# A change to a kernel

A Trainium2 kernel in raw Bass. Each change is traced through the code before it is run; then its result is given, and at the end why.

## The inputs

From the reference program:

~~~python
D_MODEL = 1024
BATCH = 1
SEQ = 256
DEPTH = 1
ATT_HEADS = 16
ATT_KV_HEADS = 2
ATT_HEAD_DIM = 64
WINDOW = 128
ROPE_DIM = ATT_HEAD_DIM // 4
ROPE_THETA = 500000.0
ML_HEADS = 8
ML_QK_DIM = 64
ML_V_DIM = 128
ML_CHUNK = 64
GATE_CAP = 15.0
PEER_HEADS = 8
PEER_KEY_DIM = 128
N_KEYS = 128
N_EXPERTS = N_KEYS * N_KEYS
PEER_TOPK = 16
PEER_TOKEN_BLOCK = 128
EPS = 1e-6
ATT_Q_W = ATT_HEADS * ATT_HEAD_DIM
ATT_KV_W = ATT_KV_HEADS * ATT_HEAD_DIM
ML_QK_W = ML_HEADS * ML_QK_DIM
ML_V_W = ML_HEADS * ML_V_DIM
IN_SPLITS = (ATT_Q_W, ATT_KV_W, ATT_KV_W, ML_QK_W, ML_QK_W, ML_V_W, ML_HEADS, ML_HEADS, ML_V_W, D_MODEL, D_MODEL)
IN_WIDTH = ATT_Q_W + 2 * ATT_KV_W + 2 * ML_QK_W + 2 * ML_V_W + 2 * ML_HEADS + 2 * D_MODEL
SB_HEADS = 8
SB_HEAD_DIM = 64
SB_WIDTH = SB_HEADS * SB_HEAD_DIM
Q_BLOCK = 128
HG_HEADS = 4
HG_KEY_DIM = 128
HG_VAL_DIM = 128
HG_KEY_WIDTH = HG_HEADS * HG_KEY_DIM
HG_WIDTH = HG_HEADS * HG_VAL_DIM
HG_CHUNK = 64
MIX_WIDTH = SB_WIDTH + HG_WIDTH
def setup_inputs(seed=0):
    out = dict(first_inputs(seed))
    for name, value in second_inputs(seed + 1).items():
        if name != "x":
            out[name + "_2"] = value
    return out
def setup_inputs(seed=0):
    import zlib
    import numpy as np
    out = dict(_drawn_inputs(seed))
    spreads = {}
    factors = {'ml_i_bias': 8.0,
     'q_norm_gain': 6.15,
     'k_norm_gain': 6.124,
     'attn_sinks': 28.399,
     'ml_out_norm_gain': 3.222,
     'norm1_g_2': 4.511,
     'q_norm_g_2': 25.824,
     'k_norm_g_2': 27.954,
     'lb_table_2': 3.214,
     'hg_norm_g_2': 8.0,
     'norm2_g_2': 13.508}
    for name, (base, spread) in spreads.items():
        noise = np.random.default_rng([zlib.crc32(name.encode()), seed]).standard_normal(out[name].shape)
        drawn = base * np.exp(spread * noise) if base else spread * noise
        out[name] = __import__('jax').numpy.asarray(drawn.astype(out[name].dtype))
    for name, factor in factors.items():
        out[name] = (out[name] * factor).astype(out[name].dtype)
    return out
~~~

## The kernel

This version passes the check below. Parts that the changes do not touch are left out, as marked.

~~~python
from contextlib import ExitStack
import numpy as np
import concourse.bass as bass
from concourse import mybir
F32 = mybir.dt.float32
R32 = mybir.dt.float32r
U32 = mybir.dt.uint32
I32 = mybir.dt.int32
ALU = mybir.AluOpType
ACT = mybir.ActivationFunctionType
AX = mybir.AxisListType.X
P = 128
S = 256
NB = S // P
D = 1024
KT = D // P
# ... lines 17 to 22 left out
MH, MQ, MV = 8, 64, 128
# ... lines 24 to 42 left out
ATT_GROUPS = ((0, 0, 8), (0, 8, 8), (1, 0, 4), (1, 4, 4), (1, 8, 4), (1, 12, 4))
NATT = len(ATT_GROUPS)
PROBS = 8 * (P + 1)
ABANK = (3, 0, 1, 2)
SCORES = (4, 6, 4, 4, 4, 4, 4, 4)
OUT_BANK = ((1, 2), (3, 0))
TURN_BANK = ((6, 7), (4, 5))
HEAD_BANK = (1, 2)
KEPT_BANK = ({"hf": 0, "hq": 1, "hv": 1}, {"hv": 1, "hf": 0, "hq": 3})
LEVEL_BANK = (0, 3)
READ_BANK = (0, 7)
SQUARE_BANK = (1, 6)
XBANK = (6, 7, 3, 2)
SBANK = (3, 1, 2, 0)
SBW = SH * SD
HGW = HH * HV
FF = -(-8 * D // (3 * 256)) * 256
W2N = 3 * SBW + 2 * HH * HK + 2 * HGW + 2 * D
CW = 512
LB = 3
PICKS = NB * PH * TOPK
ARENA_ROWS = 5
NS = ARENA_ROWS + 1 + 6
AGAIN = (0, 1, 2, 3, 11, 4, 5, 6, 7, 8, 9, 10)
PLACE = [p if p < NS - 1 else AGAIN[(p - NS + 1) % NS] for p in range(PICKS)]
EARLY_PICKS = 4
KEPT = 3
# ... lines 70 to 72 left out
KEPT_ORDER = (("hf", "hq", "hv"), ("hv", "hf", "hq"))
# ... lines 74 to 78 left out
HALF = CW // 2
SLOTS = 2
KU = KT // 2
TURNED_HM, TURNED_X2, TURNED_X3, TURNED_X4 = 4, 8, 14, 26
HI_HM, HI_X2, HI_X3, HI_X4 = 8, 16, 28, 44
LOW_HM, LOW_X3, LOW_X4 = 8, 16, 32
# ... lines 85 to 90 left out
def build(nc, a, out):
    ctx = ExitStack()
    with ctx:
# ... lines 94 to 96 left out
        def sem(name):
            if name not in made:
                made[name] = ctx.enter_context(nc.semaphore(name))
            return made[name]
# ... lines 101 to 103 left out
        ring = sb("ring", [P, SLOTS, KT, CW])
        w_hi = sb("w_hi", [P, 2, KT, HALF], R32)
        w_lo = sb("w_lo", [P, 2, KT, HALF], R32)
        xres = sb("xres", [P, NB, D])
        with ExitStack() as shared:
            xn = shared.enter_context(nc.sbuf_tensor("xn", [P, NB, D], F32))
        hT_lo = sb("hT_lo", [P, KT, S], R32)
        with ExitStack() as shared:
            x3t = shared.enter_context(nc.sbuf_tensor("x3t", [P, KT, S], F32))
        hT_hi = sb("hT_hi", [P, KT, S], R32)
# ... lines 114 to 116 left out
        ps = ctx.enter_context(nc.psum_tensor("ps", [P, 8, 512], F32))
# ... lines 118 to 133 left out
        ones = sb("ones", [P, P])
# ... lines 135 to 150 left out
        ms = sb("ms", [P, NB])
        rr = sb("rr", [P, NB])
        ssq = sb("ssq", [P, NB, 4])
# ... lines 154 to 159 left out
        mo = one.take(NB, MH * MV)
# ... lines 161 to 191 left out
        def probs_of(k):
            b, _, n = ATT_GROUPS[k]
# ... lines 194 to 220 left out
        diag_r = Area(20992).take(NB, P)
# ... lines 222 to 261 left out
        sqj = at(18432, NB, 4, S)
# ... lines 263 to 265 left out
        mixT2_hi = at(10240, KT, S, dt=R32)
        mixT2_lo = at(12288, KT, S, dt=R32)
# ... lines 268 to 304 left out
            return max([q for q in range(p) if PLACE[q] == PLACE[p]], default=None)
        def gelu_steps(g):
            return (4, 4, 4, 4) if g < NB * PH - 1 else (2, 2) + (1,) * 12
        block = ctx.enter_context(nc.Block())
        def wview(w):
            return w.rearrange("(t p) n -> p t n", p=P)
        w1 = wview(a["w_in"])
        chunks = []
        halves = []
        def add_split(name, *views):
# ... lines 315 to 321 stand in the diff
                return
            add_split(name, *[w[:, :, c0 + g * HALF:c0 + (g + 1) * HALF] for g in range(2)])
        add_split("kv", w1[:, :, AK0:MQ0])
        for nm, c0, c1 in (("aq", AQ0, AK0), ("mq", MQ0, MK0), ("mk", MK0, MV0), ("mv", MV0, MI0), ("mo", MO0, GA0), ("gates", GA0, W1N)):
            for c in range(c0, c1, CW):
                add_columns(nm, w1, c)
        NW1 = len(chunks)
        WIDE1 = len([nm for nm, _ in chunks if nm in WIDE])
        for nm in ("w_branch_attn", "w_branch_mlstm", "w_out"):
            for c in range(2):
                add_columns(nm, wview(a[nm]), c * CW)
        NML = NW1 + 2
        NO1 = NML + 2
        v = wview(a["peer_w_query"])
        NQUERY = len(chunks)
        for c in range(2):
            add_columns("query", v, c * CW)
        NPEER = len(chunks)
        w2 = wview(a["w_in_2"])
        w2_order = (("qk", 0), ("qk", 1), ("v", 2), ("hg", 6), ("g2", 9), ("g2", 10), ("g2", 7), ("g2", 8))
# ... lines 342 to 347 stand in the diff
        NOUT = len(chunks)
        v = wview(a["w_out_2"])
        for c in range(2):
            add_columns("out_2", v, c * CW)
        NFFN = len(chunks)
        fg, fu = wview(a["w_ffn_gate_2"]), wview(a["w_ffn_up_2"])
        fd = wview(a["w_ffn_down_2"])
        NFF = FF // S
        def downs(c):
            if c >= NFF - 2:
# ... lines 358 to 363 left out
        ffn_chunk = [n for n in range(NFFN, len(chunks)) if chunks[n][0] == "gate_up"]
        unit = {half: 2 * u for u, half in enumerate(half for half in halves if chunks[half[0]][0] != "query")}
        ffn_halves = [half for half in halves if half[0] >= NFFN]
        down_half = [half for half in ffn_halves if chunks[half[0]][0] == "down"]
        ffn_unit = [unit[n, 0] for n in ffn_chunk]
        FLAT = ("down", "branch_sb", "branch_hg") + WIDE
        early = unit[NPEER, 0] // 2 % 2
# ... lines 371 to 373 left out
        kept_q = [rows_w[:, i, :].rearrange("p (t c) -> p t c", c=HALF) for i in (5 - early, 7 - early)]
        RAW_SLOTS = [q for q, (where, i) in enumerate(PLACES) if where == "ring" and i < 4]
        SPLIT_SLOTS = [q for q, (where, i) in enumerate(PLACES) if where == "ring" and i >= 4]
# ... lines 377 to 380 left out
        for n, (nm, views) in enumerate(chunks):
# ... lines 382 to 386 left out
        def raw_half(n, g):
            half = ring[:, n % SLOTS, :, :].rearrange("p t c -> p (t c)")
            if n == 0:
                return half[:, 0:KT * (HALF + 2 * MH)].rearrange("p (t c) -> p t c", c=HALF + 2 * MH)
            half = half[:, g * KT * HALF:(g + 1) * KT * HALF]
            return half.rearrange("p (t c) -> p t c", c=HALF)
        def split_units(n, g):
            cols = HALF if chunks[n][0] in FLAT else chunks[n][1][g].shape[2] + (2 * MH if n == 0 else 0)
            return [(unit[n, g] + v, slice(v * KU, (v + 1) * KU), cols) for v in range(2)]
        THIRD, LAST = unit[NQUERY - 1, 0], unit[NQUERY - 1, 1]
        def hi_of(n, u):
            if THIRD <= u < LAST + 2:
                return w_hi[:, THIRD // 2 % 2] if u >= LAST else third_hi
            return w_hi[:, u // 2 % 2] if n else first_hi
        def lo_of(n, u):
            if THIRD <= u < LAST + 2:
                return w_lo[:, THIRD // 2 % 2] if u >= LAST else third_lo
            return w_lo[:, u // 2 % 2] if n else first_lo
        def upper_parts(act, n, g, first=0, last=2):
            for u, t, cols in split_units(n, g)[first:last]:
                if n == 0 and t.start == 0:
                    act.wait_ge(sem("unit_loaded"), 16)
                else:
                    act.wait_ge(slot_sem(n, g), loads[n, g])
                if n == 0 and t.start == 0:
                    act.wait_ge(sem("gate_cols"), 16)
                if LAST <= u < LAST + 2:
                    act.wait_ge(sem("unit_used"), u - 5)
                elif u >= 4 and not THIRD <= u < LAST:
                    act.wait_ge(sem("unit_used"), u - 3)
                act.activation(hi_of(n, u)[:, t, 0:cols], raw_half(n, g)[:, t, 0:cols], ACT.Copy).then_inc(sem("hi_ready"), 1)
        def lower_parts(pool, n, g, first=0, last=2):
            for u, t, cols in split_units(n, g)[first:last]:
                pool.wait_ge(sem("hi_ready"), u + 1)
                pool.tensor_tensor(lo_of(n, u)[:, t, 0:cols], raw_half(n, g)[:, t, 0:cols], hi_of(n, u)[:, t, 0:cols].bitcast(F32),
                                   ALU.subtract).then_inc(sem("lo_ready"), 1)
        def halves_of(first, last):
            return [(n, g) for n in range(first, last) for g in range(len(chunks[n][1]))]
# ... lines 425 to 442 left out
        NLEV = len(LEVELS)
# ... lines 444 to 458 left out
        def _(sp):
            for b in range(NB):
                sp.dma_start(xres[:, b, :], a["x"][b * P:(b + 1) * P, :]).then_inc(sem(f"x_loaded{b}"), 16)
            for n, (nm, views) in enumerate(chunks):
# ... lines 463 to 467 left out
                if n == NO1:
                    sp.wait_ge(sem("in_turned"), TURNED_HM + 4)
                    sp.dma_start(n2row, a["n2row"]).then_inc(sem("sk_loaded"), 16)
                    sp.dma_start(kept_w[1], w2[:, :, 3 * CW:4 * CW]).then_inc(sem("kept_loaded"), 16)
# ... lines 472 to 475 left out
                for g, v in enumerate(views):
                    m = n - SLOTS
                    if m >= 0 and chunks[m][0] != "query":
                        for half in ((g,) if len(chunks[m][1]) == 2 else (0,)):
                            sp.wait_ge(sem("lo_ready"), unit[m, half] + 2)
# ... lines 481 to 492 left out
                    if (n, g) == (NQUERY + 1, 1):
                        sp.wait_ge(sem("unit_used"), unit[NO1, 1] + 2)
                        for e in range(2):
                            sp.dma_start(kept_q[e], w2[:, :, 5 * CW + e * HALF:5 * CW + (e + 1) * HALF]).then_inc(sem("kept_loaded"), 16)
                    sp.dma_start(to, v).then_inc(slot_sem(n, g), 16)
                    if (n, g) == (NQUERY, 0):
                        sp.wait_ge(sem("unit_used"), unit[NO1 - 1, 1] + 2)
                        sp.dma_start(kept_w[2], w2[:, :, 4 * CW:5 * CW]).then_inc(sem("kept_loaded"), 16)
# ... lines 501 to 504 left out
            for b in range(NB):
                for e in range(2):
                    es = slice(e * CW, (e + 1) * CW)
                    sp.wait_ge(sem("x5_ready"), 2 * b + e + 1)
                    sp.dma_start(out[b * P:(b + 1) * P, es], xres[:, b, es]).then_inc(sem("stored"), 16)
            sp.wait_ge(sem("stored"), NB * 2 * 16)
        @block.gpsimd
        def _(pool):
# ... lines 513 to 572 left out
            for g in range(NB * PH):
# ... lines 574 to 577 left out
                for k in range(TOPK):
# ... lines 579 to 581 left out
                    elif p == 0:
                        pool.wait_ge(sem("unit_used"), LAST)
                    elif p == 1:
                        pool.wait_ge(sem("unit_used"), LAST + 2)
                    elif p == 3:
                        pool.wait_ge(sem("x_sq"), 4 * NB)
# ... lines 588 to 599 left out
        def _(pe):
# ... lines 601 to 609 left out
            def split_half(n, g, tok, bank, x_hi=hT_hi, x_lo=hT_lo, mixed=None, fresh=None):
                for u, ts, cols in split_units(n, g):
                    pe.wait_ge(sem("lo_ready"), u + 1)
                    hi, lo = hi_of(n, u), lo_of(n, u)
                    for t in range(ts.start, ts.stop):
                        if mixed is not None and t % 2 == 0:
                            pe.wait_ge(sem("mixed"), mixed + t // 2 + 1)
                        if fresh is not None:
                            pe.wait_ge(sem("in_low"), fresh + max(t + 1, 2))
                        for j in range(2):
                            js = slice(j * P, (j + 1) * P)
                            if tok:
                                to = bank[:, j * cols:(j + 1) * cols] if n else ps[:, 2 + j, 0:cols]
                                x_h, x_l = x_hi[:, t, js], x_lo[:, t, js]
                                parts = ((x_h, hi[:, t, 0:cols]), (x_h, lo[:, t, 0:cols]), (x_l, hi[:, t, 0:cols]))
                            else:
                                to = bank[:, j * S:(j + 1) * S]
                                parts = ((hi[:, t, js], x_hi[:, t, :]), (hi[:, t, js], x_lo[:, t, :]), (lo[:, t, js], x_hi[:, t, :]))
                            for e, (still, moving) in enumerate(parts):
                                ins = pe.matmul(to, still, moving, start=(t == 0 and (j == 0 or n == 0) and e == 0), stop=(t == KT - 1 and e == 2),
                                                skip_group_check=True)
                    ins.then_inc(sem("unit_used"), 1)
            banks = [None, None]
            def split_wide(n, g, evac, first, apart=0, fresh=None):
                for u, ts, _ in split_units(n, g):
                    pe.wait_ge(sem("lo_ready"), u + 1)
                    if fresh is not None:
                        pe.wait_ge(sem("in_low"), fresh)
                    hi, lo = [w[:, u // 2 % 2].rearrange("p a c -> p (a c)").rearrange("p (t c) -> p t c", c=CW) for w in (w_hi, w_lo)]
                    for j in range(2):
                        js = slice(j * P, (j + 1) * P)
                        if g == 0 and u % 2 == 0:
                            banks[j] = begin_half(evac, first, apart)
                        for i in (2 * (u % 2), 2 * (u % 2) + 1):
                            t = g * KU + i
                            if fresh is not None and j:
                                pe.wait_ge(sem("in_low"), fresh + t + 1)
                            x_h, x_l = hT_hi[:, t, js], hT_lo[:, t, js]
# ... lines 648 to 650 left out
                            ins.then_inc(sem("block_done"), 1)
                    ins.then_inc(sem("unit_used"), 1)
# ... lines 653 to 674 left out
            def attend(k):
                if k >= 3:
# ... lines 677 to 680 left out
                    for i in range(2):
                        for kb in range(b + 1):
                            v = p1[:, kb, AV0 + h0 // 8 * AD:AV0 + (h0 // 8 + 1) * AD]
                            moving = pt[:, 4 * kb + i:4 * kb + 4:2, :] if b else pt[:, i::2, :]
# ... lines 685 to 793 left out
            def out_block(g, b, first, last):
                n = NQUERY - 1
                hi, lo = hi_of(n, unit[n, g]), lo_of(n, unit[n, g])
                to = ps[:, OUT_BANK[b][g], 0:HALF]
                bs = slice(b * P, (b + 1) * P)
                for t in range(first, last):
                    if b == 0 and t % KU == 0:
                        pe.wait_ge(sem("lo_ready"), unit[n, g] + t // KU + 1)
                    x_h, x_l = mixT_hi[:, t, bs], mixT_lo[:, t, bs]
                    for e, (still, moving) in enumerate(((x_h, hi[:, t, :]), (x_h, lo[:, t, :]), (x_l, hi[:, t, :]))):
                        ins = pe.matmul(to, still, moving, start=(t == 0 and e == 0), stop=(t == KT - 1 and e == 2), skip_group_check=True)
                    if b and t % KU == KU - 1:
                        ins.then_inc(sem("unit_used"), 1)
                    elif t == KT - 1:
                        ins.then_inc(sem("block_done"), 1)
# ... lines 809 to 831 left out
            def query_block(h, b, first=0, last=KT):
                w, bs = raw_half(NQUERY, 0), slice(b * P, (b + 1) * P)
                for t in range(first, last):
                    if h == 0 and (t >= KU or b == 0):
                        pe.wait_ge(sem("in_hi"), HI_X2 + (4 * b if t >= KU else 0) + t // 2 * 2 + 2)
                    ins = pe.matmul(ps[:, HEAD_BANK[h], bs], w[:, t, h * P:(h + 1) * P], x3t[:, t, bs], start=(t == 0), stop=(t == KT - 1),
                                    skip_group_check=True)
# ... lines 839 to 886 left out
            def turn_first(_):
                for t in range(KT):
                    if t % KU == 0:
                        pe.wait_ge(sem("r3_ready"), t // KU + 1)
# ... lines 891 to 893 left out
            def turn_plain(_):
                for t in range(KT):
                    if t % KU == 0:
                        pe.wait_ge(sem("x3_ready"), t // KU + 1)
# ... lines 898 to 900 left out
            def turn_scaled(_):
                for t in range(KT):
                    if t % KU == 0:
                        pe.wait_ge(sem("r3_ready"), 2 + t // KU + 1)
# ... lines 905 to 907 left out
            def kept_step(b, i):
                nm, t = KEPT_ORDER[b][i // KT], i % KT
# ... lines 910 to 932 left out
            def level(k, b=1):
                done = NLEV * b
# ... lines 935 to 937 left out
                else:
                    pe.wait_ge(sem("x_ready"), done + k)
                    pe.wait_ge(sem("level_taken"), done + k)
                for h in range(HH):
                    if k == 0:
                        still, moving = key[b][:, h, :], hq[b][:, h, :]
                    elif k == NLEV:
                        still, moving = cross[:, h * P:(h + 1) * P], xl[1][k - 1][:, h * P:(h + 1) * P]
                    else:
                        still = moving = xl[b][k - 1][:, h * P:(h + 1) * P]
# ... lines 948 to 959 left out
            def squares(b):
                pe.wait_ge(sem("osq_ready"), b + 1)
                pe.matmul(ps[:, SQUARE_BANK[b], :], ones[:], osq[b], start=True, stop=True).then_inc(sem("osq_summed"), 1)
# ... lines 963 to 1009 left out
            def rest(k):
# ... lines 1011 to 1015 left out
                for i in range(2):
                    pe.matmul(ps[:, 4 + i, 0:3 * P], tri[:], sp_[:, k, i, :], start=True, stop=False)
                    ins = pe.matmul(ps[:, 4 + i, P:S], ones[:], sp_[:, k, i, S:3 * P], start=False, stop=True)
# ... lines 1019 to 1031 left out
            for i, (n, g) in enumerate(halves2):
                if i == 0:
                    pe.wait_ge(sem("qk2_left"), KEPT + 2)
                if chunks[n][0] in WIDE:
                    split_wide(n, g, "p2_evac", f, fresh=None if i > 1 else LOW_X3 + KT)
                else:
                    split_half(n, g, False, begin_half("p2_evac", f))
# ... lines 1039 to 1042 left out
            for v, (x_hi, x_lo) in enumerate(((ohgT_hi, ohgT_lo), (osbT_hi, osbT_lo))):
                if v:
                    pe.wait_ge(sem("osb_split"), BATCHES)
                    pe.wait_ge(sem("p2_evac"), len(halves2))
                for g in range(2):
                    for u, _, _ in split_units(N2 + v, g):
                        pe.wait_ge(sem("lo_ready"), u + 1)
                        hi, lo = [w[:, u // 2 % 2].rearrange("p a c -> p (a c)").rearrange("p (t c) -> p t c", c=CW) for w in (w_hi, w_lo)]
                        for j in range(4):
                            to = ps[:, SBANK[2 * g + j // 2] if v else 4 + 2 * g + j // 2, (j % 2) * S:(j % 2 + 1) * S]
                            js = slice(j * P, (j + 1) * P)
                            for t in range(2 * (u % 2), 2 * (u % 2) + 2):
                                for e, (still, moving) in enumerate(((hi[:, t, js], x_hi[:, t, :]), (hi[:, t, js], x_lo[:, t, :]), (lo[:, t, js], x_hi[:, t, :]))):
                                    ins = pe.matmul(to, still, moving, start=(t == 0 and j % 2 == 0 and e == 0), stop=(t == KU - 1 and e == 2),
# ... lines 1057 to 1072 stand in the diff
                units = [u for u, _, _ in split_units(n, g)]
                pe.wait_ge(sem("lo_ready"), units[1] + 1)
                w = units[0] // 2 % 2
                hi, lo = [v[:, w].rearrange("p (r t) c -> p r (t c)", r=2) for v in (w_hi, w_lo)]
                for b in range(NB):
                    for e in range(2):
                        es = slice(e * CW, (e + 1) * CW)
                        for j in range(2):
                            h_hi, h_lo = hid_hi[:, c % 4, j, b * P:(b + 1) * P], hid_lo[:, c % 4, j, b * P:(b + 1) * P]
                            for m, (still, moving) in enumerate(((h_hi, hi[:, j, es]), (h_hi, lo[:, j, es]), (h_lo, hi[:, j, es]))):
                                ins = pe.matmul(ps[:, 4 + 2 * b + e, :], still, moving, start=False, stop=(j == 1 and m == 2), skip_group_check=True)
                        ins.then_inc(sem("down_done"), 1)
            def down(c):
                n, g = down_half[c]
                pe.wait_ge(sem("hid_ready"), c + 1)
                for u, _, _ in split_units(n, g):
                    j = u % 2
                    pe.wait_ge(sem("lo_ready"), u + 1)
                    hi, lo = [w[:, u // 2 % 2].rearrange("p (r t) c -> p r (t c)", r=2)[:, j, :] for w in (w_hi, w_lo)]
                    for b in range(NB):
                        for e in range(2):
                            h_hi, h_lo = hid_hi[:, c % 4, j, b * P:(b + 1) * P], hid_lo[:, c % 4, j, b * P:(b + 1) * P]
                            es = slice(e * CW, (e + 1) * CW)
                            for m, (still, moving) in enumerate(((h_hi, hi[:, es]), (h_hi, lo[:, es]), (h_lo, hi[:, es]))):
                                ins = pe.matmul(ps[:, 4 + 2 * b + e, :], still, moving, start=(c == 0 and j == 0 and m == 0),
                                                stop=False, skip_group_check=True)
                    ins.then_inc(sem("unit_used"), 1)
# ... lines 1100 to 1113 stand in the diff
        def _(act):
            step = [0]
            def link(ins):
                step[0] += 1
                ins.then_inc(sem("act_step"), 1)
                act.wait_ge(sem("act_step"), step[0])
            act.dma_start(raw_half(0, 0)[:, :, HALF:HALF + 2 * MH], w1[:, :, MI0:MO0]).then_inc(sem("gate_cols"), 16)
            for t, v in (("pos", pos_i[:]), ("freq", freq[:])):
                act.dma_start(v, a[t]).then_inc(sem("pos_loaded"), 16)
            act.dma_start(gcol[:], a["gcol"]).then_inc(sem("gain_loaded"), 16)
            act.preload_act_table_set(LOG_EXP)
            act.wait_ge(sem("ident_ready"), 1)
            for b in range(NB):
                act.wait_ge(sem(f"x_loaded{b}"), 16)
                link(act.activation(xn1[:, b, :], xres[:, b, :], ACT.Square, accum_out=ss[:, b:b + 1]))
                link(act.activation(ms[:, b:b + 1], ss[:, b:b + 1], ACT.Ln, scale=1.0 / D, bias=eps_col[:, 0:1]))
                act.activation(rr[:, b:b + 1], ms[:, b:b + 1], ACT.Exp, scale=-0.5).then_inc(sem("r_ready"), 1)
            def upper_x1(first):
                for t in range(first, first + KU):
                    act.wait_ge(sem("in_turned"), t // 2 + 1)
                    act.activation(hT_hi[:, t, :], ps[:, 4 + t // 2, (t % 2) * S:(t % 2 + 1) * S], ACT.Copy, scale=gcol[:, 0, t:t + 1]).then_inc(sem("in_hi"), 1)
            upper_parts(act, 0, 0, 0, 1)
            act.wait_ge(sem("gain_loaded"), 16)
            upper_x1(0)
            upper_parts(act, 0, 0, 1)
            upper_x1(KU)
            upper_parts(act, *halves1[1])
# ... lines 1141 to 1145 left out
            seen = [chunks[n][0] for n in range(N2)]
            blocks = [0]
            OUT_BLOCKS = 2
            def wide_bank(n, b, apart):
                if b == 0:
                    blocks[0] += 1
                    act.wait_ge(sem("block_done"), blocks[0] + (OUT_BLOCKS if n >= NPEER else 0))
                else:
                    act.wait_ge(sem("unit_used"), unit[n, 1] + 2)
                return ps[:, (unit[n, 0] // 2 + b + apart) % LB, :]
            def leave1(n, g):
                h = unit[n, g] // 2
                nm = chunks[n][0]
                c = seen[:n].count(nm)
# ... lines 1160 to 1168 left out
                act.wait_ge(sem("unit_used"), unit[n, g] + 2)
# ... lines 1170 to 1172 left out
                if nm == "kv":
                    act.activation(p1[:, :, AV0:MQ0], ps[:, 2:4, AKV * AD:HALF], ACT.Copy)
                    act.activation(p1[:, :, MQ0:MQ0 + 2 * MH], ps[:, 2:4, HALF:HALF + 2 * MH], ACT.Copy).then_inc(sem("gates_left"), 1)
                    act.activation(sq[:, 0:NB * AKV * AD].rearrange("p (b c) -> p b c", b=NB), ps[:, 2:4, 0:AKV * AD],
                                   ACT.Square).then_inc(sem("qk_squared"), 1)
                    return
                if nm == "aq":
                    act.activation(sq, bank, ACT.Square).then_inc(sem("qk_squared"), 1)
# ... lines 1181 to 1267 left out
            def mo_gate(_):
                act.wait_ge(sem("p1_evac"), N1H - 8 - NQK)
                act.activation(mo, mo, ACT.Sigmoid).then_inc(sem("mo_ready"), 1)
# ... lines 1271 to 1313 left out
            def squares_x2(i, b0=0, b1=NB):
                act.wait_ge(sem("x2_ready"), i + 1 if i < 2 else 2 * b0 + i + 1)
                for b in range(b0, b1):
                    act.activation(sqx[:, b, i, :], xres[:, b, i * HALF:(i + 1) * HALF], ACT.Square, accum_out=ssq[:, b, i:i + 1]).then_inc(sem("x_sq"), 1)
# ... lines 1318 to 1384 left out
            act.wait_ge(sem("x_sq"), 4 * NB)
# ... lines 1386 to 1389 left out
            act.activation(rr[:], ms[:], ACT.Exp, scale=-0.5).then_inc(sem("r_ready"), 1)
# ... lines 1391 to 1400 left out
            def leave_first(_):
                act.wait_ge(sem("row_free"), PICKS // NB)
                act.activation(xres[:, 0, :], ps[:, 6:8, :].rearrange("p a b -> p (a b)"), ACT.Copy).then_inc(sem("x3_left"), 1)
                act.wait_ge(sem("x3_left"), 1)
                act.activation(h2[:, 0, :], xres[:, 0, :], ACT.Square, accum_out=ssq[:, 0, 0:1]).then_inc(sem("x3_sq"), 1)
                act.wait_ge(sem("x3_sq"), 1)
                link(act.activation(ms[:, 0:1], ssq[:, 0, 0:1], ACT.Ln, scale=1.0 / D, bias=eps_col[:, 0:1]))
                act.activation(rr[:, 0:1], ms[:, 0:1], ACT.Exp, scale=-0.5).then_inc(sem("r_ready"), 1)
            def upper_x3(b, t):
                act.wait_ge(sem("in_turned"), TURNED_X3 + (8 + t // KU * 2 + 2 if b else t // 2 + 1))
                bank = ps[:, 6 + t // KU, (t % KU) * P:(t % KU + 1) * P] if b else ps[:, XBANK[t // 2], (t % 2) * S:(t % 2) * S + P]
                act.activation(hT_hi[:, t, b * P:(b + 1) * P], bank, ACT.Copy, scale=gcol[:, 2, t:t + 1]).then_inc(sem("in_hi"), 1)
# ... lines 1413 to 1416 left out
            def scaled_x3(t):
                act.wait_ge(sem("in_turned"), TURNED_X3 + 8 + t // KU * 2 + 2)
                act.activation(x3q[:, t, :], ps[:, 6 + t // KU, (t % KU) * P:(t % KU + 1) * P], ACT.Copy,
                               scale=gcol[:, 2, t:t + 1]).then_inc(sem("x3p_ready"), 1)
            def leave_kept(b, c):
                act.wait_ge(sem("qk2_done"), KEPT * b + c + 1)
                nm = KEPT_ORDER[b][c]
# ... lines 1424 to 1448 left out
            def squares(b):
                act.wait_ge(sem("o_done"), b + 1)
                act.activation(osq[b], ps[:, READ_BANK[b], :].rearrange("p (a b) -> p a b", a=HH), ACT.Square).then_inc(sem("osq_ready"), 1)
# ... lines 1452 to 1505 left out
            act.activation(rr[:, 1:2], ms[:, 1:2], ACT.Exp, scale=-0.5).then_inc(sem("r_ready"), 1)
# ... lines 1507 to 1522 left out
            def leave2(n, g):
                nm = chunks[n][0]
# ... lines 1525 to 1531 left out
                act.wait_ge(sem("unit_used"), unit[n, g] + 2)
# ... lines 1533 to 1548 left out
            def head_squares(c):
                act.wait_ge(sem("p2_evac"), 2 * c + 2)
                act.activation(sqs[c], qk2[:, :, c * SBW:(c + 1) * SBW], ACT.Square).then_inc(sem("head_sq"), 1)
# ... lines 1552 to 1570 left out
            def hg_gate(_):
                act.wait_ge(sem("p2_evac"), 8)
                act.activation(hg, hg, ACT.Silu).then_inc(sem("hg_ready"), 1)
            def gates2(_):
# ... lines 1575 to 1577 left out
            act2 = [[] for _ in halves2]
# ... lines 1579 to 1593 left out
            next2 = halves2 + halves_of(N2, N2 + 1)
            for i, (n, g) in enumerate(halves2):
                leave2(n, g)
                upper_parts(act, *next2[i + 2])
                for part, k in act2[i]:
                    part(k)
            def upper_mix(k):
                act.wait_ge(sem("mixed_sum"), 4 + k + 1)
                act.activation(mixT2_hi[:, 2 * k:2 * k + 2, :], ps[:, 4 + k, :].rearrange("p (a b) -> p a b", a=2), ACT.Copy).then_inc(sem("mixed_hi"), 1)
            def upper_x4(i):
# ... lines 1604 to 1613 stand in the diff
            upper_mix(0)
            upper_mix(1)
            upper_parts(act, NOUT, 1)
            upper_mix(2)
            upper_mix(3)
# ... lines 1619 to 1634 stand in the diff
            def silu_gate(c):
                act.wait_ge(sem("gate_scaled"), c + 1)
                act.activation(silu[:, c % 2, :, :], silu[:, c % 2, :, :], ACT.Silu).then_inc(sem("silu_ready"), 1)
            def hidden_hi(c):
                act.wait_ge(sem("hid_sum"), c + 1)
                if c >= 4:
                    act.wait_ge(sem("unit_used"), unit[down_half[c - 4]] + 2)
                act.activation(hid_hi[:, c % 4, :, :], ps[:, (2 * c + 1) % 4, :].rearrange("p (a b) -> p a b", a=2), ACT.Copy).then_inc(sem("hid_hi"), 1)
            c = 0
            for i, (n, g) in enumerate(ffn_halves):
                for half in ffn_halves[i + 2:i + 3]:
                    upper_parts(act, *half)
                if i == 0:
                    continue
                if i == 1:
                    act.wait_ge(sem("rbc_done"), 1)
                    act.activation(rbc, ps[:, 4, 0:S], ACT.Copy).then_inc(sem("rbc_ready"), 1)
                    silu_gate(0)
                if chunks[n][0] == "gate_up" and g == 0:
                    silu_gate(c)
                elif chunks[n][0] == "gate_up":
# ... lines 1656 to 1658 left out
        def _(dve):
# ... lines 1660 to 1664 left out
            def scaled_x1(b):
                dve.wait_ge(sem("r_ready"), b + 1)
                for c in range(2):
                    dve.tensor_scalar(xn1[:, b, c * CW:(c + 1) * CW], xres[:, b, c * CW:(c + 1) * CW], rr[:, b:b + 1], None,
# ... lines 1669 to 1678 left out
            link(dve.tensor_scalar(turns, turn0, 1.0 / (2 * np.pi), MAGIC, ALU.mult, ALU.add))
# ... lines 1680 to 1687 left out
            for t in range(KT):
                dve.wait_ge(sem("in_hi"), t // 2 * 2 + 2)
                dve.scalar_tensor_tensor(out=hT_lo[:, t, :], in0=ps[:, 4 + t // 2, (t % 2) * S:(t % 2 + 1) * S], scalar=gcol[:, 0, t:t + 1],
                                         in1=hT_hi[:, t, :].bitcast(F32), op0=ALU.mult, op1=ALU.subtract).then_inc(sem("in_low"), 1)
# ... lines 1692 to 1704 left out
            def qk_squares(i):
                n = NB * (4 if i else AKV)
                dve.wait_ge(sem("qk_squared"), i + 1)
                dve.tensor_reduce(hst[:, 0, 0:n], sq[:, 0:n * AD].rearrange("p (h d) -> p h d", d=AD), AX, ALU.add).then_inc(sem("qk_ms"), 1)
# ... lines 1709 to 1766 left out
            def scores_in(k):
# ... lines 1768 to 1780 left out
                dve.tensor_reduce(a_[:, 0, 0:n], x, AX, ALU.max, negate=True).then_inc(sem("row_max"), 1)
# ... lines 1782 to 1825 left out
            def gate_att(k):
# ... lines 1827 to 1829 left out
                dve.wait_ge(sem("unit_used"), unit[n, g] + 2)
                link(dve.tensor_tensor(bank, bank, sga[:, 2 * k:2 * k + 2, :], ALU.mult))
            for t in range(KT):
                dve.wait_ge(sem("in_hi"), HI_HM + t // 2 * 2 + 2)
                dve.scalar_tensor_tensor(out=hmT_lo[:, t, :], in0=ps[:, 4 + t // 2, (t % 2) * S:(t % 2 + 1) * S], scalar=mlgain[:, t:t + 1],
                                         in1=hmT_hi[:, t, :].bitcast(F32), op0=ALU.mult, op1=ALU.subtract).then_inc(sem("in_low"), 1)
            for k in range(4):
                gate_att(k)
            def mix_low(k):
                dve.wait_ge(sem("mixed_hi"), k + 1)
                t = slice(2 * k, 2 * k + 2)
                dve.tensor_tensor(mixT_lo[:, t, :], ps[:, 4 + k, :].rearrange("p (a b) -> p a b", a=2),
                                  mixT_hi[:, t, :].bitcast(F32), ALU.subtract).then_inc(sem("mixed"), 1)
            for k, (n, g) in enumerate(halves_of(NML, NO1)):
                t = slice(2 * k, 2 * k + 2)
                bank = ps[:, 4 + k, :].rearrange("p (a b) -> p a b", a=2)
                dve.wait_ge(sem("unit_used"), unit[n, g] + 2)
                link(dve.tensor_tensor(sgm[:, t, :], bank, sgm[:, t, :], ALU.mult))
                dve.tensor_tensor(bank, ps[:, ABANK[k], :].rearrange("p (a b) -> p a b", a=2), sgm[:, t, :], ALU.add).then_inc(sem("mixed_sum"), 1)
# ... lines 1849 to 1851 left out
            def add_half(i, n, g, ready, bank):
                dve.wait_ge(sem("unit_used"), unit[n, g] + 2)
                x = xres[:, :, i * HALF:(i + 1) * HALF]
                dve.tensor_tensor(x, x, ps[:, bank, :].rearrange("p (b c) -> p b c", b=NB), ALU.add).then_inc(sem(ready), 1)
            def add_block(g, b):
                if b:
                    dve.wait_ge(sem("unit_used"), unit[NQUERY - 1, g] + 2)
                else:
                    dve.wait_ge(sem("block_done"), WIDE1 + g + 1)
                x = xres[:, b, (2 + g) * HALF:(3 + g) * HALF]
                dve.tensor_tensor(x, x, ps[:, OUT_BANK[b][g], 0:HALF], ALU.add).then_inc(sem("x2_ready"), 1)
# ... lines 1863 to 1991 left out
            def lower_x3(b, t):
                dve.wait_ge(sem("in_hi"), HI_X3 + (KT + t // KU * KU + KU if b else t // 2 * 2 + 2))
                bs = slice(b * P, (b + 1) * P)
# ... lines 1995 to 2048 left out
            def diff(b, k):
# ... lines 2050 to 2053 left out
                done = sem("diff_ready")
                if L <= 32:
                    dve.tensor_tensor(x, s, last[:, :, L - 1:L].broadcast_to([P, HH * P // (2 * L), 2 * L]), ALU.subtract).then_inc(done, 1)
                    return
                first, second = slice(0, 64), slice(64, P)
                if L == 64:
                    dve.tensor_copy(x[:, :, second], s[:, :, second])
                    dve.tensor_tensor(x[:, :, first], s[:, :, first], last[:, :, 63:64].broadcast_to([P, HH, 64]), ALU.subtract).then_inc(done, 1)
                elif b:
                    dve.tensor_copy(x[:, :, first], s[:, :, first])
                    dve.tensor_tensor(x[:, :, second], s[:, :, second], last[:, :, 63:64].broadcast_to([P, HH, 64]), ALU.add).then_inc(done, 1)
                else:
                    link(dve.tensor_tensor(ctot, s[:, :, 63], s[:, :, P - 1], ALU.add))
                    dve.tensor_tensor(x[:, :, second], s[:, :, second], s[:, :, P - 1:P].broadcast_to([P, HH, 64]), ALU.subtract)
                    dve.tensor_tensor(x[:, :, first], s[:, :, first], ctot.unsqueeze(2).broadcast_to([P, HH, 64]), ALU.subtract).then_inc(done, 1)
# ... lines 2069 to 2099 left out
            def head_sums(c):
                dve.wait_ge(sem("head_sq"), c + 1)
                dve.tensor_reduce(hst2[:, 0, :, c * SH:(c + 1) * SH], sqs[c].rearrange("p b (h d) -> p b h d", d=SD), AX, ALU.add).then_inc(sem("sb_ms"), 1)
# ... lines 2103 to 2108 left out
            for g in range(NB * PH):
# ... lines 2110 to 2114 left out
                for k in range(TOPK):
# ... lines 2116 to 2144 left out
                    if g == NB * PH - 1 and 10 <= k < 14:
                        dve.wait_ge(sem("row_free"), last_pick(XN_SLOT) + 1)
                        for t in (2 * (k - 10), 2 * (k - 10) + 1):
                            lower_x3(0, t).then_inc(sem("in_low"), 1)
# ... lines 2149 to 2152 left out
            for c in range(2):
                cs_ = slice(c * CW, (c + 1) * CW)
                dve.scalar_tensor_tensor(out=xres[:, 1, cs_], in0=pick_row(PICKS - 1, D + c * CW, CW), scalar=wgt[:, 1, TOPK - 1:TOPK],
                                         in1=ps[:, 4 + c, :], op0=ALU.mult, op1=ALU.add).then_inc(sem("x3_ready"), 1)
            dve.wait_ge(sem("x3_ready"), 2)
            dve.tensor_tensor_reduce(x3j.rearrange("p a b -> p (a b)"), xres[:, 1, :], xres[:, 1, :], 1.0, 0.0, ALU.mult, ALU.add,
                                     ssq[:, 1, 0:1]).then_inc(sem("x3_sq"), 1)
# ... lines 2160 to 2165 left out
            for t in range(KT):
                lower_x3(1, t).then_inc(sem("in_low"), 1)
# ... lines 2168 to 2182 left out
            def soft_max(j):
                dve.wait_ge(sem("sp_ln"), j + 1)
                z, e = [v[:, 2 * j:2 * j + 2, :, :].rearrange("p k a b -> p (k a b)") for v in (zm, sp_)]
                dve.scalar_tensor_tensor(out=e, in0=z, scalar=0.0, in1=e, op0=ALU.max, op1=ALU.add).then_inc(sem("sp_ready"), 1)
# ... lines 2187 to 2226 left out
            for v in range(2):
                dve.wait_ge(sem("g2_ready"), v + 1)
                for k in range(4):
                    if k % 2 == 0:
                        dve.wait_ge(sem("unit_used"), unit[N2 + v, k // 2] + 2)
                    t = slice(2 * k, 2 * k + 2)
                    bank = ps[:, SBANK[k] if v else 4 + k, :].rearrange("p (a b) -> p a b", a=2)
                    if v == 0:
                        link(dve.tensor_tensor(bank, bank, sg2[0][:, t, :], ALU.mult))
                    else:
                        link(dve.tensor_tensor(sg2[1][:, t, :], bank, sg2[1][:, t, :], ALU.mult))
                        gated = ps[:, 4 + k, :].rearrange("p (a b) -> p a b", a=2)
                        dve.tensor_tensor(gated, gated, sg2[1][:, t, :], ALU.add).then_inc(sem("mixed_sum"), 1)
                        if k % 2:
                            for i in (k - 1, k):
                                dve.wait_ge(sem("mixed_hi"), 4 + i + 1)
                                ti_ = slice(2 * i, 2 * i + 2)
                                dve.tensor_tensor(mixT2_lo[:, ti_, :], ps[:, 4 + i, :].rearrange("p (a b) -> p a b", a=2),
                                                  mixT2_hi[:, ti_, :].bitcast(F32), ALU.subtract).then_inc(sem("mixed"), 1)
            def lower_x4(i):
                for t in (2 * i, 2 * i + 1):
# ... lines 2248 to 2261 stand in the diff
            ins.then_inc(sem("r4_ready"), 1)
            dve.wait_ge(sem("rbc_ready"), 1)
            for c in range(NFF):
                dve.wait_ge(sem("unit_used"), ffn_unit[c] + 2)
                x = silu[:, c % 2, :, :]
                up = ps[:, (2 * c + 1) % 4, :].rearrange("p (a b) -> p a b", a=2)
                dve.tensor_tensor(x, ps[:, (2 * c) % 4, :].rearrange("p (a b) -> p a b", a=2), rbc.unsqueeze(1).broadcast_to([P, 2, S]),
                                  ALU.mult).then_inc(sem("gate_scaled"), 1)
                dve.wait_ge(sem("unit_used"), ffn_unit[c] + 4)
                dve.wait_ge(sem("silu_ready"), c + 1)
                dve.tensor_tensor(up, x, up, ALU.mult).then_inc(sem("hid_sum"), 1)
                dve.wait_ge(sem("hid_hi"), c + 1)
                dve.tensor_tensor(hid_lo[:, c % 4, :, :], up, hid_hi[:, c % 4, :, :].bitcast(F32), ALU.subtract).then_inc(sem("hid_ready"), 1)
            for b in range(NB):
                for e in range(2):
                    es = slice(e * CW, (e + 1) * CW)
                    dve.wait_ge(sem("down_done"), 2 * b + e + 1)
                    dve.scalar_tensor_tensor(out=xres[:, b, es], in0=ps[:, 4 + 2 * b + e, :], scalar=rr[:, b:b + 1], in1=xres[:, b, es],
                                             op0=ALU.mult, op1=ALU.add).then_inc(sem("x5_ready"), 1)
# ... lines 2281 to 2323 left out
~~~

## The check

Each version is built for the chip and then run in the instruction-level simulator with its race detector on. The run must end, and the outputs must be finite and agree with the reference within bounds. A version can fail by a data race, a semaphore race, a deadlock, NaN or inf, wrong values, a read of memory that it has not written, or a refusal by the build. The simulator fills memory that was never written with NaN and refuses most reads of bytes that still belong to an earlier tile.

## Change 1, to the kernel above

~~~diff
--- before.py
+++ after.py
@@ -315,7 +315,7 @@
             for g in range(len(views)):
                 halves.append((len(chunks), g))
             chunks.append((name, views))
-        WIDE = ('mv', 'mo', 'v', 'qk')
+        WIDE = ('mv', 'mo', 'v', 'qk', 'out_2')
         def add_columns(name, w, c0):
             if name in WIDE:
                 add_split(name, *[w[:, g * KU:(g + 1) * KU, c0:c0 + CW] for g in range(2)])
@@ -342,6 +342,7 @@
         for nm, c in w2_order:
             add_columns(nm, w2, c * CW)
         N2 = len(chunks)
+        WIDE2 = len([nm for nm, _ in chunks[NPEER:N2] if nm in WIDE])
         v = wview(a["w_branch_2"])
         for nm, t in (("branch_hg", KU), ("branch_sb", 0)):
             add_split(nm, *[v[:, t:t + KU, g * CW:(g + 1) * CW] for g in range(2)])
@@ -1057,16 +1058,51 @@
                                                     skip_group_check=True)
                         ins.then_inc(sem("unit_used"), 1)
             def turn_sum(i):
-                pe.wait_ge(sem("x4_ready"), i + 1)
+                pe.wait_ge(sem("x4_ready"), 2 * (i // 2) + 2)
                 for t in (2 * i, 2 * i + 1):
                     for b in range(NB):
                         ins = pe.transpose(ps[:, 4 + i, (t % 2) * S + b * P:(t % 2) * S + (b + 1) * P], xres[:, b, t * P:(t + 1) * P], ident[:])
                 ins.then_inc(sem("in_turned"), 1)
-            for i, (n, g) in enumerate(halves_of(NOUT, NFFN)):
-                split_half(n, g, True, ps[:, SBANK[i], :], mixT2_hi, mixT2_lo, 4)
-                if i:
-                    turn_sum(i - 1)
-            turn_sum(3)
+            def out_wide(c, g):
+                for u, ts, _ in split_units(NOUT + c, g):
+                    pe.wait_ge(sem("lo_ready"), u + 1)
+                    hi, lo = [w[:, u // 2 % 2].rearrange("p a c -> p (a c)").rearrange("p (t c) -> p t c", c=CW) for w in (w_hi, w_lo)]
+                    pe.wait_ge(sem("mixed"), 4 + (2 if g == 0 else 4))
+                    for b in range(NB):
+                        bs = slice(b * P, (b + 1) * P)
+                        for i in (2 * (u % 2), 2 * (u % 2) + 1):
+                            t = g * KU + i
+                            x_h, x_l = mixT2_hi[:, t, bs], mixT2_lo[:, t, bs]
+                            for e, (still, moving) in enumerate(((x_h, hi[:, i, :]), (x_h, lo[:, i, :]), (x_l, hi[:, i, :]))):
+                                ins = pe.matmul(ps[:, SBANK[2 * c + b], :], still, moving, start=(t == 0 and e == 0), stop=(t == KT - 1 and e == 2),
+                                                skip_group_check=True)
+                        if b == 0 and t == KT - 1:
+                            ins.then_inc(sem("block_done"), 1)
+                    ins.then_inc(sem("unit_used"), 1)
+            for c in range(2):
+                for g in range(2):
+                    out_wide(c, g)
+                    if c and g == 0:
+                        turn_sum(0)
+                        turn_sum(1)
+            def first_gates():
+                n = ffn_chunk[0]
+                gate, up = [split_units(n, g) for g in range(2)]
+                for (u, ts, _), bank, done in ((gate[0], 0, 1), (up[0], 1, 0), (gate[1], 0, 2), (up[1], 1, 1)):
+                    pe.wait_ge(sem("lo_ready"), u + 1)
+                    hi, lo = hi_of(n, u), lo_of(n, u)
+                    for t in range(ts.start, ts.stop):
+                        pe.wait_ge(sem("in_low"), LOW_X4 + t + 1)
+                        for j in range(2):
+                            js = slice(j * P, (j + 1) * P)
+                            for e, (still, moving) in enumerate(((hi[:, t, js], hT_hi[:, t, :]), (hi[:, t, js], hT_lo[:, t, :]), (lo[:, t, js], hT_hi[:, t, :]))):
+                                ins = pe.matmul(ps[:, bank, j * S:(j + 1) * S], still, moving, start=(t == 0 and j == 0 and e == 0),
+                                                stop=(t == KT - 1 and e == 2), skip_group_check=True)
+                    if done:
+                        ins.then_inc(sem("unit_used"), done)
+                    if u == gate[0][0]:
+                        turn_sum(2)
+                        turn_sum(3)
             def last_down(c):
                 n, g = down_half[c]
                 pe.wait_ge(sem("hid_ready"), c + 1)
@@ -1100,14 +1136,14 @@
             for c, n in enumerate(ffn_chunk):
                 if c >= 2:
                     pe.wait_ge(sem("hid_ready"), c - 1)
-                for g in range(2):
-                    split_half(n, g, False, ps[:, (2 * c + g) % 4, :], fresh=None if c or g else LOW_X4)
-                    if c == 0 and g == 1:
-                        pe.wait_ge(sem("r4_ready"), 1)
-                        pe.wait_ge(sem("in_low"), LOW_X4 + 2)
-                        for b in range(NB):
-                            ins = pe.matmul(ps[:, 4, b * P:(b + 1) * P], ones[:], diag_r[:, b, :], start=True, stop=True)
-                        ins.then_inc(sem("rbc_done"), 1)
+                for g in range(2 if c else 0):
+                    split_half(n, g, False, ps[:, (2 * c + g) % 4, :])
+                if c == 0:
+                    first_gates()
+                    pe.wait_ge(sem("r4_ready"), 1)
+                    for b in range(NB):
+                        ins = pe.matmul(ps[:, 4, b * P:(b + 1) * P], ones[:], diag_r[:, b, :], start=True, stop=True)
+                    ins.then_inc(sem("rbc_done"), 1)
                 for e in downs(c):
                     (last_down if e == NFF - 1 else down)(e)
         @block.scalar
@@ -1604,10 +1640,10 @@
                 act.wait_ge(sem("in_turned"), TURNED_X4 + i + 1)
                 for t in (2 * i, 2 * i + 1):
                     act.activation(hT_hi[:, t, :], ps[:, 4 + i, (t % 2) * S:(t % 2 + 1) * S], ACT.Copy, scale=gcol[:, 3, t:t + 1]).then_inc(sem("in_hi"), 1)
-            def squares_x4(i):
-                act.wait_ge(sem("x4_ready"), i + 1)
-                for b in range(NB):
-                    act.activation(sqj[:, b, i, :], xres[:, b, i * HALF:(i + 1) * HALF], ACT.Square, accum_out=ssq[:, b, i:i + 1]).then_inc(sem("x_sq"), 1)
+            def squares_x4(c, b):
+                act.wait_ge(sem("x4_ready"), 2 * c + b + 1)
+                act.activation(sqj[:, b, 2 * c:2 * c + 2, :], xres[:, b, c * CW:(c + 1) * CW].rearrange("p (a s) -> p a s", s=S), ACT.Square,
+                               accum_out=ssq[:, b, c:c + 1]).then_inc(sem("x_sq"), 1)
             upper_parts(act, N2 + 1, 0)
             upper_parts(act, N2 + 1, 1)
             upper_parts(act, NOUT, 0)
@@ -1619,16 +1655,17 @@
             act.preload_act_table_set(LOG_EXP)
             upper_parts(act, NOUT + 1, 0)
             upper_parts(act, NOUT + 1, 1)
+            squares_x4(0, 0)
+            squares_x4(0, 1)
+            upper_parts(act, NFFN, 0)
             upper_x4(0)
-            squares_x4(0)
-            upper_parts(act, NFFN, 0)
             upper_x4(1)
-            squares_x4(1)
+            upper_parts(act, NFFN, 1, 0, 1)
+            squares_x4(1, 0)
+            upper_parts(act, NFFN, 1, 1, 2)
+            squares_x4(1, 1)
             upper_x4(2)
             upper_x4(3)
-            upper_parts(act, NFFN, 1)
-            squares_x4(2)
-            squares_x4(3)
             act.wait_ge(sem("x4_sum"), 1)
             link(act.activation(ms[:], ms[:], ACT.Ln, scale=1.0 / D, bias=eps_col[:, 0:1]))
             act.activation(rr[:], ms[:], ACT.Exp, scale=-0.5).then_inc(sem("r_ready"), 1)
@@ -2248,14 +2285,20 @@
                     dve.wait_ge(sem("in_hi"), HI_X4 + 2 * i + 2)
                     dve.scalar_tensor_tensor(out=hT_lo[:, t, :], in0=ps[:, 4 + i, (t % 2) * S:(t % 2 + 1) * S], scalar=gcol[:, 3, t:t + 1],
                                              in1=hT_hi[:, t, :].bitcast(F32), op0=ALU.mult, op1=ALU.subtract).then_inc(sem("in_low"), 1)
-            for i, (n, g) in enumerate(halves_of(NOUT, NFFN)):
-                add_half(i, n, g, "x4_ready", SBANK[i])
-                if 1 <= i <= 2:
-                    lower_x4(i - 1)
-            lower_x4(2)
-            lower_x4(3)
-            dve.wait_ge(sem("x_sq"), 4 * NB + 4 * NB)
-            dve.tensor_reduce(ms[:], ssq[:], AX, ALU.add).then_inc(sem("x4_sum"), 1)
+            def add_wide(c, b):
+                if b:
+                    dve.wait_ge(sem("unit_used"), unit[NOUT + c, 1] + 2)
+                else:
+                    dve.wait_ge(sem("block_done"), WIDE1 + 2 + WIDE2 + c + 1)
+                x = xres[:, b, c * CW:(c + 1) * CW]
+                dve.tensor_tensor(x, x, ps[:, SBANK[2 * c + b], :], ALU.add).then_inc(sem("x4_ready"), 1)
+            for c in range(2):
+                for b in range(NB):
+                    add_wide(c, b)
+                lower_x4(2 * c)
+                lower_x4(2 * c + 1)
+            dve.wait_ge(sem("x_sq"), 4 * NB + 2 * NB)
+            dve.tensor_reduce(ms[:], ssq[:, :, 0:2], AX, ALU.add).then_inc(sem("x4_sum"), 1)
             dve.wait_ge(sem("r_ready"), R_X4 + 1)
             for b in range(NB):
                 ins = dve.tensor_scalar(diag_r[:, b, :], ident[:], rr[:, b:b + 1], None, ALU.mult)
~~~

### Trace

**1. Diff in order.**
- `WIDE` gains `'out_2'`: its halves become K halves `[P, 4, 512]`, and `FLAT` takes the name too.
- `WIDE2` is new, a count used in a `block_done` threshold.
- `turn_sum(i)` now waits for `x4_ready` at 2·(i//2)+2.
- `out_wide(c, g)` replaces `split_half` for `out_2`. It touches banks `SBANK[2c+b]`, `mixed`, `block_done` and `unit_used`.
- `first_gates` replaces the two `split_half` calls of the first FFN chunk. It touches banks 0 and 1, interleaves `turn_sum(2)` and `turn_sum(3)`, and increments `unit_used` by 1, 0, 2, 1.
- The wait for `LOW_X4 + 2` before the `rbc` matmul is removed.
- ScalarE: `squares_x4(c, b)` covers 512 columns, and its calls are reordered with `upper_x4` and `upper_parts`.
- VectorE: `add_wide(c, b)` replaces `add_half`; the `x_sq` threshold becomes 6·NB; the reduce reads `ssq[:, :, 0:2]`.

**2. Shapes of the split.** `add_split` gives two views of 4·512 = 2048 words per partition. `raw_half` is KT·HALF = 8·256 = 2048 words. `split_units` takes `cols = HALF` for a FLAT name, so unit v covers flat words v·1024 to v·1024+1023. The view with `c=CW` reads rows `i` = 2(u%2) and 2(u%2)+1, which are those words. Unit numbers are even-based, so `u % 2` equals v. These agree. The line forming the DMA destination `to` is left out.

**3. Does `block_done` reach the right number?** The existing ScalarE wait for wide chunks after NPEER is `blocks[0] + OUT_BLOCKS`, with OUT_BLOCKS = 2. That is one count per wide chunk plus two from `out_block`. From NPEER to N2 the wide chunks are qk, qk, v, so WIDE2 = 3. `out_wide(c, 1)` adds one count at b = 0, t = 7. `add_wide(c, 0)` wants `WIDE1 + 2 + WIDE2 + c + 1`, the count after that event. MATMULs complete in program order by the Trainium skill's TensorE page, so b = 0 of the bank is complete then.

**4. Are the banks free when `out_wide` starts?** Banks by (c, b) are 3, 1, 2, 0, since `SBANK = (3, 1, 2, 0)`. They last held `branch_sb` results, which VectorE reads at `ps[:, SBANK[k]...]`. `out_wide(0, 0)` waits for `mixed` ≥ 6, which follows k = 0 and 1 and frees banks 3 and 1. The c = 1 trips come after a wait for 8, after k = 3. Operands are covered too: t = 0..3 needs mixed pairs 0 and 1. `turn_sum(0)` and `turn_sum(1)` overwrite banks 4 and 5 after `mixed` ≥ 8, whose increments follow the VectorE reads and, through `mixed_hi`, the ScalarE ones.

**5. Weight slots and `unit_used`.** Let N = unit of (NOUT, 0); the FFN starts at U = N+8. ScalarE waits `u - 3` before reusing the slot of u−4: U wants N+5, U+1 N+6, U+2 N+7, U+3 N+8. In `first_gates` the counts become U+1 after gate unit 0, U+3 after gate unit 1 (up unit 0 finished before it), then U+4. At U+3, units U, U+1 and U+2 are really finished, so no later slot is overwritten early. VectorE's `ffn_unit[0] + 2` is met at U+3, after gate is complete.

An increment of 2 from a matmul is new; the Trainium skill's overview gives compute increments as 1, yet no printed line shows the builder refusing 2. It is left open.

**6. Can the new order hang?**
- ScalarE passes `squares_x4(0, *)` at `x4_ready` 2, then splits U and U+1 at N+5 and N+6, both given by `out_wide(1, 0)`.
- `turn_sum(0)` and `turn_sum(1)` need `x4_ready` 2.
- `upper_x4(0)` and `upper_x4(1)` follow, and VectorE lowers them to `in_low` LOW_X4+4.
- `out_wide(1, 1)` needs only units split earlier.
- U+2, then `squares_x4(1, 0)`, U+3 and `squares_x4(1, 1)` depend on that trip and on `add_wide(1, *)`.
- Gate unit 0 needs `in_low` +4; `turn_sum(2)` and `turn_sum(3)` need `x4_ready` 4; `upper_x4(2)` and `upper_x4(3)` need those.

No cycle appears. `x_sq` gains 4 = 2·NB, matching its new threshold.

**7. Do the banks of `first_gates` overlap reads still pending?** Gate accumulates in bank 0, up in bank 1. Bank 1 was `SBANK[1]`, read by `add_wide(0, 1)`. VectorE runs that before `lower_x4(0)`, whose `in_low` increments gate unit 0 awaits; bank 1 closes.

Bank 0 is `SBANK[3]`, the result of `out_wide(1, *)` for b = 1, read by `add_wide(1, 1)`. VectorE's order is add(0,0), add(0,1), lower 0, lower 1, add(1,0), add(1,1), lower 2, lower 3. Gate unit 0 has `ts` = 0..3, so its waits are:
- `pe.wait_ge(sem("lo_ready"), u + 1)`, i.e. U+1;
- `pe.wait_ge(sem("in_low"), LOW_X4 + t + 1)`, at most LOW_X4+4.

LOW_X4+4 is reached by `lower_x4(1)`, before `add_wide(1, 0)` and `add_wide(1, 1)`. `lo_ready` U+1 needs `hi_ready` for U, which ScalarE issues after `x4_ready` 2 and `unit_used` N+5. Neither implies `x4_ready` 4.

**8. Does any other line order the pair?** `turn_sum(2)` waits for `x4_ready` 4, but it runs only after gate unit 0's matmuls (`if u == gate[0][0]`). The FFN loop's `hid_ready` wait is for c ≥ 2. The old sequence ended with `turn_sum(3)`, waiting for `x4_ready` 4 ahead of the gates; that protection is gone. `add_wide(1, 1)` itself starts on `unit_used` ≥ unit[NOUT+1, 1]+2 = N+8, the very increment that ends `out_wide(1, 1)`. TensorE's next work is gate unit 0. So the first matmul, with `start` true, may overwrite bank 0 while or before VectorE reads it. Both touch all 128 partitions; by the Trainium skill's PSUM page, a matmul write and a VectorE read of one bank and quadrant must be semaphore-ordered.

**9. Remaining places.** The removed `LOW_X4 + 2` wait guarded bank 4 before `rbc`; `first_gates` has waited for LOW_X4+8 by then, so that closes. The `sqj` slice `[P, 2, 256]` matches its rearranged input. Both written `ssq` columns are the ones reduced.

**10. Weighing.** The bank 0 write by gate unit 0 and the bank 0 read by `add_wide(1, 1)` have no ordering path on any schedule, and both become eligible at about the same time. Corrupted `xres` columns could follow, but the unordered access is met first. The increment of 2 is a lesser, unproved doubt. The forecast is a data race on PSUM bank 0.

Verdict before the run: it fails with a data race (chance of passing: 5 in 100).

### Result

The version failed with a data race.

~~~text
PsumBankConflict: PSUM bank conflict (core 0): DVE READ(ps) and the earlier PE WRITE(ps) both use PSUM bank 0, partitions 0-31, and nothing orders them: the earlier instruction is PE instruction #3727 and engine DVE is only synchronized with PE instructions through #3708.
Prior Instruction I-6146 :  PE Matmult wait:S[in_low]>=36 out=[dt.float32@ps_set:[[4096, 128], [1, 256]]] in=[dt.float32r@hT_hi_set+768:[[2048, 128], [1, 256]], dt.float32r@w_hi_set+2816:[[4096, 128], [1, 128]]] start_tensor_calc=False stop_tensor_calc=False tile_size=(128, 128) tile_position=(0, 0) 
Current Instruction I-11758 : DVE TensorTensor wait:S[unit_used]>=122 out=[dt.float32@xres_set+1536:[[2048, 128], [1, 512]]] in=[dt.float32@xres_set+1536:[[2048, 128], [1, 512]], dt.float32@ps_set:[[4096, 128], [1, 512]]] op=AluOpType.add  update:S[x4_ready]++1
~~~

## Trying a fix

Steps 7 and 8: #3727 is gate unit 0 (`in_low` 36, bank 0); the DVE read is `add_wide(1, 1)`, synchronized through #3708. The gate needs `x4_ready` 4 first. Running up unit 0 before `turn_sum(2)` keeps the interleave: bank 1 is already ordered by `turn_sum(0)`.

~~~diff
--- before.py
+++ after.py
@@ -1089,5 +1089,5 @@
                 n = ffn_chunk[0]
                 gate, up = [split_units(n, g) for g in range(2)]
-                for (u, ts, _), bank, done in ((gate[0], 0, 1), (up[0], 1, 0), (gate[1], 0, 2), (up[1], 1, 1)):
+                for (u, ts, _), bank, done in ((up[0], 1, 0), (gate[0], 0, 1), (gate[1], 0, 2), (up[1], 1, 1)):
                     pe.wait_ge(sem("lo_ready"), u + 1)
                     hi, lo = hi_of(n, u), lo_of(n, u)
@@ -1101,5 +1101,5 @@
                     if done:
                         ins.then_inc(sem("unit_used"), done)
-                    if u == gate[0][0]:
+                    if u == up[0][0]:
                         turn_sum(2)
                         turn_sum(3)
~~~

`turn_sum(2)` now waits for `x4_ready` 4 before any write to bank 0. `unit_used` still becomes U+1, U+3 and U+4, each after the units that it frees. Up unit 0 needs U+2 split, which ScalarE does once `unit_used` reaches N+7, inside `out_wide(1, 1)`, so no cycle appears. Left-out lines, such as the order of the Pool splits, and a second fault hidden behind the first remain risks; a pass is likely. Chance of passing: 86 in 100.

The patched version passed the check.

The pass confirms that with up unit 0 first the bank 0 conflict is gone and the build, waits and values hold; the patched version was not run on a chip. The patch cures the fault: gate unit 0 now follows `turn_sum(2)`. The first FFN matmuls now need `lo_ready` U+3 instead of U+1. A wait for `x4_ready` 4 before gate unit 0 was another place to mend.

## Why change 1 failed

The rule that decides is the one that step 8 cites: two engines that use one PSUM bank and quadrant must be ordered. In the kernel before the change `turn_sum(3)`, with its wait for `x4_ready` 4, stood ahead of the gates.

A chip could be harmed: a collision gives an error and wrong reads, and the gate matmul with `start` may overwrite sums not yet added.

The trace in hindsight. Steps 7 and 8 decided it and hold. Step 8 speaks of the first matmul, with `start` true; the checker names a later one of the same unit, `start_tensor_calc=False`, on the same bank and for the same cause.

Step 5's doubt, an increment of 2, is still present in the patched version: the build and simulator accept it. The chip is not settled by that. Step 2 left the DMA destination line open, as it is not printed.

To carry over. When work is moved ahead of a step whose wait also guarded a PSUM bank, list each bank and quadrant the moved matmuls write and find a wait that follows the last read or write there by another engine. A count raised by that engine before that access does not serve.
